# A change to a kernel

A Trainium2 kernel in raw Bass. Each change is traced through the code before it is run; then its result is given, and at the end why.

## The inputs

From the reference program:

~~~python
D_MODEL = 1024
BATCH = 1
SEQ = 256
DEPTH = 1
D_CONV = D_MODEL // 2
D_POOL = D_MODEL // 2
D_SC = D_MODEL // 2
CONV_A_K = 31
SC_K = 3
POOL_WINDOWS = (2, 4, 8, 16)
N_POOL_GROUPS = len(POOL_WINDOWS)
POOL_GROUP_DIM = D_POOL // N_POOL_GROUPS
POOL_OUT_DIM = D_MODEL // N_POOL_GROUPS
MAX_WINDOW = max(POOL_WINDOWS)
N_BRANCH = 3
PROJ_SPLITS = (D_CONV, 2 * D_CONV, 2 * D_CONV + D_POOL, 2 * D_CONV + D_POOL + D_SC,
               2 * D_CONV + D_POOL + 2 * D_SC, 2 * D_CONV + D_POOL + 3 * D_SC)
D_IN_PROJ = 2 * D_CONV + D_POOL + 3 * D_SC + N_BRANCH * D_MODEL
N_MEM = 256
XATTN_HEADS = 4
XATTN_HEAD_DIM = D_MODEL // XATTN_HEADS
MOE_GROUPS = 4
EXPERTS_PER_GROUP = 4
N_EXPERTS = MOE_GROUPS * EXPERTS_PER_GROUP
EXPERT_TOP_K = 2
D_EXPERT = D_MODEL // 4
EPS = 1e-6
GRID_W = 64
ATT_HEADS = 8
ATT_KV_HEADS = 2
ATT_HEAD_DIM = 64
ATT_Q_DIM = ATT_HEADS * ATT_HEAD_DIM
ATT_KV_DIM = ATT_KV_HEADS * ATT_HEAD_DIM
ATT_BLOCK = 128
ROPE_THETA = 10000.0
X_HEADS = 4
def setup_inputs(seed=0):
    out = dict(first_inputs(seed))
    for name, value in second_inputs(seed + 1).items():
        if name != "x":
            out[name + "_2"] = value
    return out
def setup_inputs(seed=0):
    import zlib
    import numpy as np
    out = dict(_drawn_inputs(seed))
    spreads = {}
    factors = {'pool_scale': 3.448,
     'norm_x_g': 8.0,
     'norm_mem_g': 3.503,
     'b_rg': 28.109,
     'b_re': 22.265,
     'q_norm_g_2': 8.0,
     'k_norm_g_2': 6.54,
     'conv_b_2': 3.912,
     'hg_lb_2': 2.778,
     'hg_out_norm_g_2': 3.006}
    for name, (base, spread) in spreads.items():
        noise = np.random.default_rng([zlib.crc32(name.encode()), seed]).standard_normal(out[name].shape)
        drawn = base * np.exp(spread * noise) if base else spread * noise
        out[name] = jnp.asarray(drawn.astype(out[name].dtype))
    for name, factor in factors.items():
        out[name] = (out[name] * factor).astype(out[name].dtype)
    return out
~~~

## The kernel

This version passes the check below. Parts that the changes do not touch are left out, as marked.

~~~python
from contextlib import ExitStack
import numpy as np
import concourse.bass as bass
from concourse import mybir
ALU = mybir.AluOpType
ACT = mybir.ActivationFunctionType
F32 = mybir.dt.float32
F32R = mybir.dt.float32r
BF16 = mybir.dt.bfloat16
I32 = mybir.dt.int32
AX_X = mybir.AxisListType.X
P = 128
T = 256
# ... lines 14 to 20 left out
UNITS = 4
EARLY = 2
SB = 3
STAT = 7
ACC = 4
# ... lines 26 to 29 left out
EXPERTS = 16
# ... lines 31 to 33 left out
QH = 8
# ... lines 35 to 46 left out
C_V2 = C_MOE + 3 * EXPERTS
# ... lines 48 to 79 left out
U_XO2 = U_ATT2 + 8
U_FFN = U_XO2 + 4
BY_COLUMNS = (7, 9)
# ... lines 83 to 92 stand in the diff
def slot_gate(p, i):
    return (0, 4, 1, 2 + i)[p]
def banks(p, i):
    return (4, 2, 4, 2 * i)[p]
FIRST_PASS = [sum(len(windows(p)) for p, _ in EXPERT_ORDER[:n]) for n in range(EXPERTS + 1)]
def gate_half(n):
# ... lines 99 to 110 stand in the diff
SUM_TILES = {0: (0, 2, 4, 6), 4: (0, 6), 5: (0, 2, 4, 6)}
def sum_tiles(k):
    return SUM_TILES.get(k, (0,))
# ... lines 114 to 121 left out
for _name, _n in (("mix_g", 8), ("pool_s", 8), ("x_g", 8), ("mem_g", 8), ("ffn_g", 8), ("f_g", 8),
# ... lines 123 to 127 left out
    _at += _n
# ... lines 129 to 131 left out
for _name, _n in (("ident", 128), ("rcnt", 4 * PADW), ("cos", T), ("sin", T), ("rot", 128),
# ... lines 133 to 135 left out
    _at += _n
# ... lines 137 to 139 left out
for _name, _n in (("slot", SLOTS), ("earlier", P), ("bias", 20), ("group", 4), ("tie", 4), ("row", 4)):
    MOE[_name] = _at
    _at += _n
NMOE = _at
def build(nc, stream, xt_in, memt_in, mem2t_in, small_in, const_in, mask_in, router_in, moe_in, gain_in, out_rows):
    ctx = ExitStack()
    with ctx:
        def sb(name, shape, dt=F32):
            return ctx.enter_context(nc.sbuf_tensor(name, shape, dt))
        def sem(name):
            return ctx.enter_context(nc.semaphore(name))
        psum = ctx.enter_context(nc.psum_tensor("psum", [P, 8, 512], F32))
# ... lines 152 to 180 left out
        WORK = 12800
        ACT_AT = 8192
        PAIR = DK * T
        LINE = 512
        X_AT = WORK + 8
        HID_AT = WORK + LINE // 4 + 5 * T
        Y_AT = X_AT + 2 * PAIR
# ... lines 188 to 192 left out
        def at(name, start, shape, dt):
            return nc.alloc_sbuf_tensor_at(name, shape, dt, offset=area_at + 4 * start)
        work = at("work", 0, [P, WORK], F32)
        xh, xl = (at(n, X_AT + i * PAIR, [P, DK, T], F32R) for i, n in enumerate(("xh", "xl")))
        yh, yl = (at(n, Y_AT + i * PAIR, [P, DK, T], F32R) for i, n in enumerate(("yh", "yl")))
        ypair = at("ypair", Y_AT, [P, 2 * PAIR], F32)
        slots = at("slots", 0, [P, 2, DK, SLOTS], F32R)
# ... lines 200 to 205 stand in the diff
        def f32(ap):
            return ap.bitcast(F32)
        def mc(name, n, i=0):
            return moe_const[:, MOE[name] + i:MOE[name] + i + n]
# ... lines 210 to 215 left out
        class Region:
            def __init__(self, start=0):
                self.at = start
            def __call__(self, *dims):
# ... lines 220 to 225 left out
                elif len(dims) == 3:
# ... lines 227 to 266 left out
        both = r(2, 2 * T)
# ... lines 268 to 353 left out
        half_done = sem("half_done")
# ... lines 355 to 366 left out
        x_new = sem("x_new")
# ... lines 368 to 431 left out
        gathered = sem("gathered")
        gather_act = sem("gather_act")
        gate_step = sem("gate_step")
# ... lines 435 to 440 stand in the diff
        low_copied = sem("low_rows_copied")
        both_added = sem("both_rows_added")
        hid_made = sem("hid_made")
# ... lines 444 to 446 left out
        y_hi = sem("y_hi")
        y_split = sem("y_split")
# ... lines 449 to 495 left out
            def upto(self, c):
                while self.next <= min(c, HALVES - 1):
                    self.issue(self.next, 0)
                    self.skip_to(self.next + 1)
# ... lines 500 to 518 left out
        def others_gathered(j):
            return 4 + OTHER_ORDER.index(j) + 1
        def other_by_act(j):
            return j < 8 or j % 2 == 0
        def other_taken(j):
            mine = [x for x in OTHER_ORDER if other_by_act(x) == other_by_act(j)]
            return 2 + mine.index(j) + 1
        def in_attention_order(heads, group, turn, out):
            for h in range(group):
                turn(h)
            for g in range(0, heads, group):
                if g + group < heads:
                    turn(g + group)
                out(g)
                for h in range(g + group + 1, min(g + 2 * group, heads)):
                    turn(h)
        def turn_units(u, heads, group, between=None):
            seq = []
            in_attention_order(heads, group, lambda h: seq.extend(["turn"] + ["between"] * (between[h] if between else 0)),
# ... lines 538 to 546 left out
        def _(sp):
            group_at = {}
            def load(c):
                if c in MOE_HALVES:
                    p, h = MOE_HALVES[c]
# ... lines 552 to 566 left out
            for c in range(RAW, HALVES):
                b = c - RAW
                if b in NATIVE:
                    sp.wait_ge(half_done, b + 1)
# ... lines 571 to 580 left out
        def _(pe):
# ... lines 582 to 601 left out
            def project(n, x):
                u = units.take()
                free_bank(u)
                for j in range(2):
                    c = 2 * n + j
                    wait_split(c)
                    columns(psum[:, u % UNITS, j * T:(j + 1) * T], SLOT[c], x).then_inc(half_done, 1)
            def project_rows(n, x):
                u = units.take()
                free_bank(u)
                for j in range(2):
                    c = 2 * n + j
                    wait_split(c)
                    for t in range(TT):
                        q = slice(t * P, (t + 1) * P)
                        for kk in range(DK // 2):
                            k = j * DK // 2 + kk
                            w = slice(kk * 256, (kk + 1) * 256)
                            last = three(psum[:, u % UNITS, t * 256:(t + 1) * 256], x[0][:, k, q], x[1][:, k, q],
                                         wh[:, SLOT[c], w], wl[:, SLOT[c], w], k == 0 and t == 0, k == DK - 1,
                                         skip_group_check=True)
                    last.then_inc(half_done, 1)
            def project_two(n, x, ready):
                u0 = units.take(2)
                free_bank(u0 + 1)
                for i, m, end in ((0, 0, 1), (1, 0, 1), (2, 0, 1), (0, 1, 2), (1, 1, 2), (2, 1, 2), (3, 0, 2),
# ... lines 628 to 638 left out
                    if m == 3:
                        last.then_inc(half_done, 1)
# ... lines 641 to 650 left out
            def native_two(n, u0):
# ... lines 652 to 668 left out
                for i in range(4):
                    if i == 1:
                        pe.wait_ge(x_new, 4 * 6)
# ... lines 672 to 676 left out
                    last.then_inc(half_done, 1)
            def project_mix_two(n):
# ... lines 679 to 695 left out
                for i in range(4):
# ... lines 697 to 701 left out
                    product(i, (2, 3), stop=True).then_inc(half_done, 1)
            def two_units(n, x, u0, wait_tile=None):
                def part(m, end=None):
# ... lines 705 to 707 left out
                    for i in range(4):
# ... lines 709 to 718 left out
                        if end == 4:
                            last.then_inc(half_done, 1)
# ... lines 721 to 763 left out
            def attention(base, heads, group, scores, values, between=None):
# ... lines 765 to 789 left out
                def out(g):
                    u = units.take()
                    free_bank(u)
                    pe.wait_ge(copied, base + g + group)
# ... lines 794 to 801 left out
                def rest():
# ... lines 803 to 823 left out
            def project_native(n, x, tile_ready=None, between=None):
                u = units.take()
                free_bank(u)
                for j in range(2):
# ... lines 828 to 839 left out
                    last.then_inc(half_done, 1)
                    if between and j == 0:
                        between()
            def native_rows(n, x, u):
                products = [(j, t, kk) for j in range(2) for t in range(TT) for kk in range(DK // 2)]
                def part(start, stop):
                    if start == 0:
                        free_bank(u)
                    for j, t, kk in products[start:stop]:
# ... lines 849 to 851 left out
                        last = matmul(psum[:, u % UNITS, t * 256:(t + 1) * 256], x[:, k, t * P:(t + 1) * P],
                                      raw[:, c % RAW, kk * 256:(kk + 1) * 256], k == 0 and t == 0, k == DK - 1,
                                      skip_group_check=True)
                        if t == TT - 1 and kk == DK // 2 - 1:
                            last.then_inc(half_done, 1)
# ... lines 857 to 890 left out
            for m in range(4):
                u = units.take()
                free_bank(u)
                for j in range(2):
                    last = matmul(psum[:, u % UNITS, j * T:(j + 1) * T],
                                  raw[:, (2 * C_POOL + 1) % RAW, m * 256 + j * P:m * 256 + (j + 1) * P], pT[:, m, :], True, True)
                    if m == 3:
                        last.then_inc(half_done, 1)
                if m < 3:
                    last.then_inc(pool_full, 1)
            for m in range(4):
                for i, (high, low, ready) in enumerate(((cy_h, cy_l, c_split), (ay_h, ay_l, a_split))):
# ... lines 903 to 907 left out
                    for j in range(2):
                        for k in range(4):
                            w = slice(k * 256 + j * P, k * 256 + (j + 1) * P)
                            last = three(psum[:, u % UNITS, j * T:(j + 1) * T], wh[:, SLOT[c], w], wl[:, SLOT[c], w],
                                         high[:, k, :], low[:, k, :], k == 0, k == 3)
                    last.then_inc(half_done, 1)
# ... lines 914 to 921 left out
            early, rest = attention(0, 4, 1, cross_scores, cross_values)
# ... lines 923 to 925 left out
            rest()
# ... lines 927 to 929 left out
            def key(start, stop):
                for i in range(start, stop):
# ... lines 932 to 937 left out
                    if k == DK - 1:
                        last.then_inc(half_done, 1)
# ... lines 940 to 962 left out
            def turn_x(t):
                q = slice(t * P, (t + 1) * P)
                for k in range(DK):
                    out = psum[:, turn_bank(t) + k // 4, (k % 4) * P:(k % 4 + 1) * P]
                    matmul(out, xh[:, k, q], ident_r[:], k % 4 == 0, False, skip_group_check=True)
                    last = matmul(out, xl[:, k, q], ident_r[:], False, True, skip_group_check=True)
# ... lines 969 to 975 left out
            matmul(psum[:, STAT, 0:4], mc("earlier", P), ohg[:, 0, :], True, True)
            matmul(psum[:, STAT, 4:8], ones, ohg[:, 0, :], True, False)
            matmul(psum[:, STAT, 4:8], mc("earlier", P), ohg[:, 1, :], False, True)
# ... lines 979 to 996 left out
            def gather_other(j):
                if j >= 4:
                    pe.wait_ge(gather_act if other_by_act(j - 4) else gather_dve, other_taken(j - 4))
                elif j == 3:
                    pe.wait_ge(gather_dve, 2)
                elif j == 0:
                    pe.wait_ge(act_free, act_count(U_K2))
                k = j // 2
                x = (turn_h, turn_l)[j % 2]
                for t in range(TT):
                    last = matmul(psum[:, j % 4, 0:SLOTS - P], x[:, t, k * P:(k + 1) * P], slot_of[:, t, P:SLOTS],
                                  t == 0, t == TT - 1)
                last.then_inc(gathered, 1)
            def gates_and_others():
                gather_other(3)
                for t in range(TT):
                    matmul(psum[:, 4, t * P:(t + 1) * P], dest[:, t:t + 1].to_broadcast([P, P]), ident, True, True)
                gather_other(0)
                pe.wait_ge(gates_ready, 1)
                for w in range(4):
# ... lines 1017 to 1021 left out
                    if w:
                        gather_other(w + 3)
                gather_other(7)
            pe.wait_ge(slot_rest, TT)
            gather_other(1)
            gather_other(2)
# ... lines 1028 to 1040 stand in the diff
                        if h == 3 and p == 3 and w == 3:
                            last.then_inc(first_done, 1)
                        for kk in range(2):
                            k = 2 * h + kk
                            col = slice(kk * 512, (kk + 1) * 512)
                            if p == 0:
                                last = two_products(psum[:, 6 + q % 2, :], slots[:, 0, k, 0:P],
                                                    wh[:, SLOT[c], col], wl[:, SLOT[c], col], k == 0, k == DK - 1)
                            else:
                                last = three(psum[:, 6 + q % 2, :], slots[:, 0, k, w * P:(w + 1) * P],
                                             slots[:, 1, k, w * P:(w + 1) * P], wh[:, SLOT[c], col], wl[:, SLOT[c], col],
                                             k == 0, k == DK - 1)
                    last.then_inc(half_done, 1)
            def turn_hidden(n, i=0):
                q = FIRST_PASS[n] + i
                rows = FEW if EXPERT_ORDER[n][0] == 0 else P
                pe.wait_ge(hid_made, q + 1)
                for f in range(2):
                    last = nc.tensor.transpose(psum[:, 6 + q % 2, f * P:f * P + rows],
                                               hid[0:rows, q % 2, f * P:(f + 1) * P], ident[0:rows, 0:rows])
                last.then_inc(hid_turned, 1)
            def expert_down(n, fs):
                p, j = EXPERT_ORDER[n]
                if n == 0:
                    pe.wait_ge(gates_taken, 1)
# ... lines 1066 to 1072 stand in the diff
                        for h in range(2):
                            col = slice(h * 512, (h + 1) * 512)
                            start, stop = j == 0 and f == 0 and p != 1, j == 3 and f == 1 and p != 1
                            if p == 0:
                                last = two_products(psum[:, banks(p, i) + h, :], hid_h[:, q % 4, f, :],
                                                    wh[:, SLOT[c], col], wl[:, SLOT[c], col], start, stop)
                            else:
                                last = three(psum[:, banks(p, i) + h, :], hid_h[:, q % 4, f, :], hid_l[:, q % 4, f, :],
# ... lines 1081 to 1120 stand in the diff
                def product(a, t, k, tok, w, c, half):
                    return matmul(psum[:, ACC + 2 * tok + half, :], a[:, t % 2, k, tok * P:(tok + 1) * P],
                                  w[:, SLOT[c], half * 512:(half + 1) * 512], False, False, skip_group_check=True)
                def down(c0, t, i):
# ... lines 1125 to 1135 left out
                    for k in range(2):
# ... lines 1137 to 1140 left out
                        last.then_inc(half_done, 1)
# ... lines 1142 to 1158 left out
                def turn_residual():
                    pe.wait_ge(x_new, 4 * 6)
# ... lines 1161 to 1166 left out
                def step(t, i):
                    c0 = 2 * (first_chunk + 2 + 3 * t)
                    for q in range(2):
                        u = u0 + 2 * t + q
                        pe.wait_ge(unit_free, i * UNITS + freed(U_FFN) + u - UNITS + 1 - U_FFN + q)
                        for j in range(2):
                            c = c0 + 2 * q + j
                            pe.wait_ge(low_ready, i * per_pass + split_count(c))
                            columns(psum[:, u % UNITS, j * T:(j + 1) * T], SLOT[c], xg).then_inc(half_done, 1)
# ... lines 1176 to 1187 left out
            pe.wait_ge(x_new, 12)
# ... lines 1189 to 1192 left out
            def level(i):
                h = 2 ** (i - 1) if i else 0
                for hp in range(2):
# ... lines 1196 to 1200 left out
                    for hd in (2 * hp, 2 * hp + 1):
                        for c in range(2):
# ... lines 1203 to 1205 left out
                            elif i < 8:
# ... lines 1207 to 1265 left out
            def fill(i, tokens=(0, 1)):
# ... lines 1267 to 1271 left out
                elif j == 0:
# ... lines 1273 to 1278 left out
                else:
                    for t in tokens:
                        for kk in range(DK // 2):
                            k = j * DK // 2 + kk
                            last = matmul(psum[:, STAT, t * 256:(t + 1) * 256], x[:, k, t * P:(t + 1) * P],
                                          raw[:, c % RAW, kk * 256:(kk + 1) * 256], k == 0 and t == 0, k == DK - 1,
                                          skip_group_check=True)
                if tokens[-1] == TT - 1:
                    last.then_inc(half_done, 1)
# ... lines 1288 to 1325 left out
            early, rest = attention(4, QH, 2, gqa_scores, gqa_values, beside_attention)
# ... lines 1327 to 1351 left out
            early, rest = attention(12, 4, 1, cross_scores, cross_values)
# ... lines 1353 to 1364 left out
        def _(act):
# ... lines 1366 to 1399 left out
            def out_units(k, chunk, unit, gain_name, beyond):
                for m in range(4):
                    high.upto(min(2 * (chunk + m) + 5, 2 * chunk + 7) if m < 3 else beyond)
                    act.wait_ge(half_done, 2 * (chunk + m) + 2)
# ... lines 1404 to 1406 left out
            def next_input(n, k, name, base):
                for m in range(4):
                    q = slice(2 * m, 2 * m + 2)
                    act.wait_ge(x_new, base + m + 1)
# ... lines 1411 to 1416 left out
            def round_high(c, i):
                act.wait_ge(landed[c % RAW], i * PASS_LANDED + 16 * (c // RAW + 1))
                if SLOT_BEFORE[c] is not None:
                    act.wait_ge(half_done, i * PASS + (SLOT_BEFORE[c] + 1))
                nc.scalar.copy(wh[:, SLOT[c], :], raw[:, c % RAW, :]).then_inc(hi_ready, 1)
            high = Splitter(round_high)
            def after(n):
                high.upto(2 * n + 1 + SPLIT)
# ... lines 1425 to 1430 left out
            high.upto(4)
# ... lines 1432 to 1434 left out
            high.upto(5)
# ... lines 1436 to 1442 left out
            def from_unit(n, u, out, f=ACT.Copy):
                after(n)
                act.wait_ge(half_done, 2 * n + 2)
# ... lines 1446 to 1464 left out
            def split_memory(i, pair, parts=range(4)):
                act.wait_ge(memn_ready, i + 1)
                for m in parts:
                    q = slice(2 * m, 2 * m + 2)
                    nc.scalar.copy(pair[:, q, :], memn[:, i, q, :]).then_inc(mem_hi, 1)
            act.wait_ge(half_done, 2 * C_K1)
            split_memory(0, xh)
# ... lines 1472 to 1485 left out
            high.upto(2 * C_MERGE + 1)
# ... lines 1487 to 1544 left out
            high.upto(2 * (C_MERGE + 3) + 1)
            from_unit(C_V1B, 43, vm[:, :, 768:1024])
            for n in range(C_WO, C_Q1):
                after(n)
                square_part(3, n - C_WO, xT, x_new, 0)
# ... lines 1550 to 1560 left out
            for n in range(C_XO1, C_K2):
                high.upto(min(2 * n + 5, 2 * C_K2 - 1))
                square_part(4, n - C_XO1, xT, x_new, 4)
# ... lines 1564 to 1577 left out
            def hidden_high(n, i=0):
                q = FIRST_PASS[n] + i
                rows = FEW if EXPERT_ORDER[n][0] == 0 else P
                act.wait_ge(hid_turned, q + 1)
                nc.scalar.copy(hid_h[:, q % 4, :, 0:rows],
# ... lines 1583 to 1589 stand in the diff
                                       psum[:, banks(p, i) + h, :].rearrange("p (o s) -> p o s", o=4)
                                       ).then_inc(y_hi, 1)
            def take_key(m):
                act.wait_ge(half_done, 2 * (C_K2 + m) + 2)
                nc.scalar.copy(kT[:, 2 * m:2 * m + 2, :], unit_view(U_K2 + m)).then_inc(act_free, 1)
            def take_first(i):
                act.wait_ge(gathered, i + 1)
                out, got = first_view(i)
                nc.scalar.copy(out, got).then_inc(gather_act, 1)
            def take_other(j):
                act.wait_ge(gathered, others_gathered(j))
                out, got = other_view(j)
                nc.scalar.copy(out, got).then_inc(gather_act, 1)
# ... lines 1603 to 1608 left out
            high.upto(2 * C_MOE)
# ... lines 1610 to 1612 left out
            high.upto(2 * C_MOE + 2)
            take_first(2)
            high.upto(2 * C_MOE + 3)
            take_key(0)
            take_other(1)
            take_other(2)
# ... lines 1619 to 1634 stand in the diff
                    expert_silu(FIRST_PASS[n + 1] - 1)
                high.upto(gate_half(n) + 7)
                if p == 0:
                    few_silu(q, j)
                if n == 0:
                    for i in range(4, 8):
                        take_other(i)
# ... lines 1642 to 1660 stand in the diff
                last = 2 * (first_chunk + 2 + 3 * (count - 1)) + 3
                assert high.next == 2 * (first_chunk + 2) + 4, (high.next, first_chunk)
                whole = passes if last < HALVES else passes - 1
# ... lines 1664 to 1666 left out
                high.skip_to(2 * (first_chunk + 2) + 4 + PASS * whole)
                for t in range(2 * whole, count - 1):
                    step(t, 0)
                high.skip_to(2 * (first_chunk + 2 + 3 * (count - 1)) + 4)
            squares(5, xT, x_new, 8)
# ... lines 1672 to 1676 left out
            for m in range(4):
                square_part(6, m, xT, x_new, 12)
# ... lines 1679 to 1707 left out
            def take_fill(n):
                act.wait_ge(half_done, 2 * (C_FILL + n) + 2)
# ... lines 1710 to 1722 left out
            def beside_attention(h):
# ... lines 1724 to 1727 left out
                elif h == 4:
                    high.upto(2 * C_WO2 + 1)
                elif h == 6:
# ... lines 1731 to 1733 left out
                    high.upto(2 * C_WO2 + 3)
# ... lines 1735 to 1751 left out
            high.upto(2 * C_Q2 + 3)
            next_input(0, 8, "pre_x_g", 16)
            act.wait_ge(half_done, 2 * C_V2B + 2)
# ... lines 1755 to 1765 left out
            high.upto(2 * C_FFN + 6)
# ... lines 1767 to 1789 left out
            high.upto(2 * C_FFN + 7)
# ... lines 1791 to 1797 left out
            for t in range(TT):
                for h in range(2):
                    m = 2 * t + h
                    act.wait_ge(sum_done, 4 + m + 1)
                    fn(sq_flat[:, 512 * m:512 * (m + 1)], psum[:, ACC + m, :], ACT.Square,
# ... lines 1803 to 1851 left out
        def _(dve):
# ... lines 1853 to 1860 left out
            def tt(out, a, b, op):
                return v.tensor_tensor(out, a, b, op)
# ... lines 1863 to 1865 left out
            rest = Splitter(subtract)
            def full(n):
                rest.upto(2 * n + 3)
                dve.wait_ge(half_done, 2 * n + 2)
# ... lines 1870 to 1895 left out
            def residual(chunk, name):
                for m in range(4):
# ... lines 1898 to 1905 left out
                    tt(q, unit_view(u), q, ALU.add).then_inc(x_new, 1)
# ... lines 1907 to 1910 left out
                    dve.wait_ge(x_new, upd[0])
# ... lines 1912 to 2026 left out
            def split_memory(i, h, l, parts=range(4)):
                for m in parts:
                    q = slice(2 * m, 2 * m + 2)
                    dve.wait_ge(mem_hi, 4 * i + m + 1)
                    last = tt(l[:, q, :], memn[:, i, q, :], f32(h[:, q, :]), ALU.subtract)
                    if m == 3:
                        last.then_inc(mem_split, 1)
# ... lines 2034 to 2073 left out
            for m in range(4):
# ... lines 2075 to 2083 left out
                tt(yl[:, q, :], merged[:, q, :], f32(yh[:, q, :]), ALU.subtract).then_inc(merged_ready, 1)
# ... lines 2085 to 2099 left out
            def attention(base, heads, group, scale, take_out, between=None, ahead=None):
# ... lines 2101 to 2127 left out
                def out(g):
                    dve.wait_ge(o_done, base + g + group)
# ... lines 2130 to 2136 left out
                def rest():
# ... lines 2138 to 2142 left out
                    in_attention_order(heads, group, turn, out)
                return (early, rest, invert) if between else (early, rest)
            def cross_out(h, u):
                q = slice(2 * h, 2 * h + 2)
                link(v.tensor_copy(yh[:, q, :], unit_view(u)))
                return tt(yl[:, q, :], unit_view(u), f32(yh[:, q, :]), ALU.subtract)
# ... lines 2149 to 2152 left out
            early, later = attention(0, 4, 1, 1.0 / 16, cross_out, ahead=lambda i: rest.upto(2 * C_XO1 + 2 + i))
# ... lines 2154 to 2177 left out
            for t in range(TT):
                last = v.scalar_tensor_tensor(lt[:, t, :], psum[:, 6, 20 * t:20 * (t + 1)], cols[:, 1, t:t + 1],
                                              mc("bias", 20), ALU.mult, ALU.add)
# ... lines 2181 to 2184 left out
            link(tt(eqp[:], lt[:, :, 0:4], b4(gmx[:]), ALU.is_equal))
            link(tt(eqp[:], eqp[:], prio, ALU.mult))
            link(v.tensor_reduce(eqm[:], eqp[:], AX_X, ALU.max))
            tt(ohg[:], eqp[:], b4(eqm[:]), ALU.is_equal).then_inc(groups_ready, 1)
# ... lines 2189 to 2197 left out
            link(v.scalar_tensor_tensor(size, count, 4.0, mc("tie", 4), ALU.mult, ALU.add))
# ... lines 2199 to 2201 left out
            link(tt(larger[:], mc("group", 4).unsqueeze(2).to_broadcast([P, 4, 4]),
                    rank.unsqueeze(1).to_broadcast([P, 4, 4]), ALU.is_equal))
            link(tt(larger[:], larger[:], mc("group", 4).unsqueeze(1).to_broadcast([P, 4, 4]), ALU.mult))
# ... lines 2205 to 2209 left out
            link(v.tensor_scalar(second, rank, 1.0, over, ALU.is_equal, ALU.mult))
            v.tensor_scalar(shared[:, 0:1], mc("row", 1, 3), over, None, ALU.is_lt)
            v.tensor_scalar(shared[:, 1:2], mc("row", 1, 3), over, None, ALU.is_ge)
# ... lines 2213 to 2217 left out
            for t in range(TT):
                v.tensor_scalar(slot_of[:, t, 0:P], mc("slot", P), dest[:, t:t + 1], None,
                                ALU.is_equal).then_inc(slot_ready, 1)
# ... lines 2221 to 2223 left out
            for t in range(TT):
                v.tensor_scalar(slot_of[:, t, P:SLOTS], mc("slot", SLOTS - P, P), dest[:, t:t + 1], None,
                                ALU.is_equal).then_inc(slot_rest, 1)
            def take_first(i):
                dve.wait_ge(gathered, i + 1)
                out, got = first_view(i)
                v.tensor_copy(out, got).then_inc(gather_dve, 1)
            def take_other(j):
                dve.wait_ge(gathered, others_gathered(j))
                out, got = other_view(j)
                v.tensor_copy(out, got).then_inc(gather_dve, 1)
            def best(values, top, chosen):
                link(v.tensor_reduce(top[:], values[:], AX_X, ALU.max))
                link(tt(eqp[:], values[:], b4(top[:]), ALU.is_equal))
                link(tt(eqp[:], eqp[:], prio, ALU.mult))
                link(v.tensor_reduce(eqm[:], eqp[:], AX_X, ALU.max))
                link(tt(chosen[:], eqp[:], b4(eqm[:]), ALU.is_equal))
# ... lines 2241 to 2245 left out
            rest.upto(2 * C_MOE)
            take_first(1)
            rest.upto(2 * C_MOE + 2)
            take_first(3)
            rest.upto(2 * C_MOE + 3)
# ... lines 2251 to 2276 left out
            def hidden_low(n, i=0):
                q = FIRST_PASS[n] + i
                few = EXPERT_ORDER[n][0] == 0
                turned = psum[:, 6 + q % 2, 0:T].rearrange("p (f s) -> p f s", f=2)
                dve.wait_ge(hid_hi, q + 1)
                if few:
                    low = tt(hid_h[:, q % 4, :, FEW:P], turned[:, :, 0:FEW], f32(hid_h[:, q % 4, :, 0:FEW]), ALU.subtract)
                else:
                    low = tt(hid_l[:, q % 4], turned, f32(hid_h[:, q % 4]), ALU.subtract)
                low.then_inc(hid_split, 1)
# ... lines 2287 to 2309 stand in the diff
                    dve.wait_ge(silu_done, q + 1)
                    if p == 0:
                        made = v.scalar_tensor_tensor(hid[0:FEW, q % 2, :], both[0:FEW, q % 2, T:2 * T],
                                                      gslot[0:FEW, g, j:j + 1], sg[0:FEW, q % 2, :], ALU.mult, ALU.mult)
                    else:
                        made = v.scalar_tensor_tensor(hid[:, q % 2, :], psum[:, 6 + q % 2, T:2 * T],
# ... lines 2316 to 2339 stand in the diff
                passes = (count - 1) // 2
                assert rest.next == 2 * (first_chunk + 2) + ahead, (rest.next, first_chunk)
                last = 2 * (first_chunk + 2 + 3 * (count - 1)) + 3
# ... lines 2343 to 2348 left out
                in_loop[0], in_loop[1] = before + 2 * whole, 0
                rest.skip_to(2 * (first_chunk + 2) + ahead + PASS * whole)
                return whole
# ... lines 2352 to 2358 stand in the diff
            recip(5)
            dve.wait_ge(rstd_ready, 6)
            for m in range(4):
# ... lines 2362 to 2364 left out
                last.then_inc(x_new, 1)
                upd[0] += 1
                dve.wait_ge(x_new, upd[0])
                gain("pre_mix_g", m)
                if m < 2:
                    rest.upto(2 * C_WIN2 + 2 + m)
# ... lines 2371 to 2411 left out
            for n, j0 in enumerate((4, 0, 2)):
# ... lines 2413 to 2415 left out
                row = psum[:, u % UNITS, 0:w * T].rearrange("p (a t) -> p a t", a=w)
                v.scalar_tensor_tensor(aqn[:, j0:j0 + w, :], row, sm("q_g" if j0 < 4 else "k_g"), aqk[:, j0:j0 + w, :],
# ... lines 2418 to 2420 left out
            for n, j0 in enumerate((4, 0, 2)):
# ... lines 2422 to 2425 left out
                row = psum[:, u % UNITS, 0:w * T].rearrange("p (a t) -> p a t", a=w)
                if n:
                    dve.wait_ge(roped, n)
                if j0 < 4:
                    tt(rtmp[:, 0:w, :], row, sin, ALU.mult).then_inc(unit_free, 1)
                    link(tt(aqk[:, j0:j0 + w, :], aqn[:, j0:j0 + w, :], cos, ALU.mult))
                    dve.wait_ge(unit_free, freed(u + 1))
                else:
                    tt(rtmp[:, 0:w, :], row, sin, ALU.mult)
# ... lines 2435 to 2475 left out
            def collect(i):
                if i:
                    dve.wait_ge(unit_free, freed(collected[0]))
                for hp in range(2):
# ... lines 2480 to 2489 left out
                    elif i < 8:
# ... lines 2491 to 2495 left out
            def split_mix(m):
                q = slice(2 * m, 2 * m + 2)
                dve.wait_ge(unit_free, freed(units.n))
                link(v.tensor_copy(yh[:, q, :], mix2[:, q, :]))
                tt(yl[:, q, :], mix2[:, q, :], f32(yh[:, q, :]), ALU.subtract).then_inc(mix_split, 1)
            def beside_attention(h):
# ... lines 2502 to 2509 left out
                if h == 5:
# ... lines 2511 to 2515 left out
                    rest.upto(2 * C_WO2 + 1)
# ... lines 2517 to 2528 left out
                if h == 7:
                    for hp in range(2):
# ... lines 2531 to 2538 left out
                        tt(yl[:, p, :], q, f32(yh[:, p, :]), ALU.subtract).then_inc(rec_ready, 1)
# ... lines 2540 to 2559 left out
            def post(k, y, taken, first, name=None, weights=None):
                n = BY_COLUMNS.index(k)
                row = psum[:, STAT, 0:T]
# ... lines 2563 to 2569 left out
                for m in range(4):
                    q = slice(2 * m, 2 * m + 2)
                    dve.wait_ge(taken, first + m)
                    if name and m == 0:
# ... lines 2574 to 2577 left out
                        v.nop().then_inc(x_new, 1)
                    else:
                        link(tt(y[:, q, :], y[:, q, :], two(row), ALU.mult))
                        tt(xT[:, q, :], xT[:, q, :], y[:, q, :], ALU.add).then_inc(x_new, 1)
# ... lines 2582 to 2624 left out
            def ffn_pad(f, half, c, i):
                u = U_FFN + 2 * f + half
                dve.wait_ge(half_done, i * PASS + (c + 2))
# ... lines 2628 to 2680 left out
    def put(name, a, at=0):
# ... lines 2682 to 2715 left out
    def units(at, w, order, c0=0, cut=halves):
# ... lines 2717 to 2745 left out
        both = np.concatenate([a["w_e_gate"][0, e], a["w_e_up"][0, e]], axis=1)
# ... lines 2747 to 2754 left out
    def put(name, x, at=0):
# ... lines 2756 to 2814 left out
~~~

## The check

Each version is built for the chip and then run in the instruction-level simulator with its race detector on. The run must end, and the outputs must be finite and agree with the reference within bounds. A version can fail by a data race, a semaphore race, a deadlock, NaN or inf, wrong values, a read of memory that it has not written, or a refusal by the build. The simulator fills memory that was never written with NaN and refuses most reads of bytes that still belong to an earlier tile.

## Change 1, to the kernel above

~~~diff
--- before.py
+++ after.py
@@ -83,10 +83,13 @@
 ACT_UNITS = frozenset((*range(3, 8), *range(10, 31), 43, U_K2, *range(U_WO2, U_V2B + 1), *range(U_XO2, U_FFN)))
 EXPERT_ORDER = tuple((p, j) for p, j in (
     (0, 0), (0, 1), (3, 0), (0, 2), (1, 0), (3, 1), (0, 3), (1, 1),
-    (1, 2), (3, 2), (1, 3), (2, 0), (2, 1), (2, 2), (2, 3), (3, 3)))
+    (1, 2), (3, 2), (1, 3), (2, 0), (2, 1), (3, 3), (2, 2), (2, 3)))
 SLOTS = 4 * P
 FEW = P // 2
-MEMORY_PARTS = (4, 5, 8, 9)
+MEMORY_PARTS = {5: (0, 1), 9: (2, 3)}
+SUMS = {0: 9, 3: 15, 2: 16}
+SUM_ORDER = (0, 2, 3, 1)
+SCATTER = (0, 3, 6, 7)
 OTHER_ORDER = (1, 2, 3, 0, *range(4, 16))
 def windows(p):
     return ((0,), (3,), (1,), (2, 3))[p]
@@ -99,12 +102,20 @@
     return 2 * C_MOE + (6 * n - 2 if n else 0)
 def down_half(n):
     return 2 * C_MOE + (6 * n + 8 if n < EXPERTS - 1 else 6 * n + 4)
+def mixed(n):
+    return EXPERT_ORDER[n][0] == 0 and n > 1 and EXPERT_ORDER[n - 1][0] == 3
+def gate_at(n, h):
+    return gate_half(n) + h + (1 if mixed(n) and h > 1 else 0)
+def down_at(n, f):
+    if n + 1 < EXPERTS and mixed(n + 1):
+        return gate_half(n + 1) + 2 + 3 * f
+    return down_half(n) + f
 MOE_HALVES = {}
 for _n, (_p, _j) in enumerate(EXPERT_ORDER):
     for _h in range(4):
-        MOE_HALVES[gate_half(_n) + _h] = (_p, 6 * _j + _h)
+        MOE_HALVES[gate_at(_n, _h)] = (_p, 6 * _j + _h)
     for _h in range(2):
-        MOE_HALVES[down_half(_n) + _h] = (_p, 6 * _j + 4 + _h)
+        MOE_HALVES[down_at(_n, _h)] = (_p, 6 * _j + 4 + _h)
 assert sorted(MOE_HALVES) == list(range(2 * C_MOE, 2 * C_V2))
 def act_count(u):
     return sum(x in ACT_UNITS for x in range(u + 1))
@@ -200,6 +211,7 @@
         turn_h, turn_l = (at(n, Y_AT + i * PAIR, [P, TT, D], F32R) for i, n in enumerate(("turn_h", "turn_l")))
         back = at("back", X_AT, [P, 4, T], F32R)
         hid_h, hid_l = (at(n, HID_AT + i * 1024, [P, 4, 2, P], F32R) for i, n in enumerate(("hid_h", "hid_l")))
+        dest_row = at("dest_row", X_AT + 3584, [P, T], F32)
         ident_r = at("ident_r", 11584, [P, P], F32R)
         act_h, act_l = (at(n, ACT_AT + i * 4 * T, [P, 2, 2, T], F32R) for i, n in enumerate(("act_h", "act_l")))
         router_h, router_l = (at(n, 10240 + i * DK * 20, [P, DK, 20], F32R) for i, n in enumerate(("router_h", "router_l")))
@@ -435,6 +447,7 @@
         gates_summed = sem("gates_summed")
         gates_taken = sem("gates_taken")
         slot_rest = sem("slot_rest")
+        back_ready = sem("back_ready")
         lsel_ready = sem("lsel_ready")
         gather_dve = sem("gather_dve")
         silu_done = sem("silu_done")
@@ -1028,13 +1041,16 @@
             def two_products(out, a, b_h, b_l, start, stop):
                 matmul(out, a, b_h, start, False)
                 return matmul(out, a, b_l, False, stop)
-            def up_and_gate(n):
+            def up_and_gate(n, hs=range(4)):
                 p, _ = EXPERT_ORDER[n]
-                for h in range(4):
-                    c = gate_half(n) + h
+                for h in hs:
+                    c = gate_at(n, h)
                     wait_split(c)
                     if n == 0:
                         pe.wait_ge((gather_act, gather_dve)[h % 2], 1 + h // 2)
+                    elif n == 2:
+                        pe.wait_ge(gather_act, other_taken(4 * h + 2))
+                        pe.wait_ge(gather_dve if h > 1 else gather_act, other_taken(4 * h + 3))
                     for q, w in enumerate(windows(p), FIRST_PASS[n]):
                         if h == 0 and q >= 2:
                             pe.wait_ge(hid_split, q - 1)
@@ -1066,7 +1082,7 @@
                 elif p == 2 and j == 0:
                     pe.wait_ge(y_split, 1)
                 for f in fs:
-                    c = down_half(n) + f
+                    c = down_at(n, f)
                     wait_split(c)
                     for i, q in enumerate(range(FIRST_PASS[n], FIRST_PASS[n + 1])):
                         pe.wait_ge(hid_split, q + 1)
@@ -1081,40 +1097,51 @@
                                              wh[:, SLOT[c], col], wl[:, SLOT[c], col], start, stop)
                     last.then_inc(half_done, 1)
             def scatter(w):
-                pe.wait_ge(y_split, max(w + 1, 2))
+                pe.wait_ge(y_split, max(SUM_ORDER.index(w) + 1, 3))
                 for o in range(DK):
-                    out = psum[:, ACC + o // 2, (o % 2) * T:(o % 2 + 1) * T]
+                    out = psum[:, SCATTER[o // 2], (o % 2) * T:(o % 2 + 1) * T]
                     for h in range(2):
                         last = matmul(out, slots[:, h, o, w * P:(w + 1) * P], back[:, w, :],
-                                      w == 0 and o % 2 == 0 and h == 0, w == 3 and h == 1, skip_group_check=True)
-                    if w == 3 and o % 2:
+                                      w == SUM_ORDER[0] and o % 2 == 0 and h == 0, w == SUM_ORDER[3] and h == 1,
+                                      skip_group_check=True)
+                    if w == SUM_ORDER[3] and o % 2:
                         last.then_inc(sum_done, 1)
             for n in range(EXPERTS):
                 p = EXPERT_ORDER[n][0]
-                if n == 2:
-                    pe.wait_ge(gather_act, other_taken(14))
-                    pe.wait_ge(gather_dve, other_taken(15))
-                up_and_gate(n)
                 if n == 0:
+                    up_and_gate(0)
                     gates_and_others()
                 elif n == 1:
+                    up_and_gate(1)
                     turn_hidden(0)
                     for j in range(8, 12):
                         gather_other(j)
-                    expert_down(0, (0,))
-                    for j in range(12, 16):
-                        gather_other(j)
+                    expert_down(0, (0, 1))
                     turn_hidden(1)
-                    expert_down(0, (1,))
+                elif mixed(n):
+                    up_and_gate(n, (0, 1))
+                    expert_down(n - 1, (0,))
+                    up_and_gate(n, (2, 3))
+                    expert_down(n - 1, (1,))
+                    turn_hidden(n)
                 else:
-                    expert_down(n - 1, (0,) if p else (0, 1))
+                    if n == 2:
+                        up_and_gate(2, (0,))
+                        for j in range(12, 16):
+                            gather_other(j)
+                        up_and_gate(2, (1, 2, 3))
+                    else:
+                        up_and_gate(n)
+                    few = EXPERT_ORDER[n - 1][0] == 0
+                    expert_down(n - 1, (0, 1) if few else (0,))
                     turn_hidden(n)
-                    if p:
+                    if not few:
                         expert_down(n - 1, (1,))
                     if p == 3:
                         turn_hidden(n, 1)
             expert_down(EXPERTS - 1, (0, 1))
-            for w in range(4):
+            pe.wait_ge(back_ready, 1)
+            for w in SUM_ORDER:
                 scatter(w)
             def steps(first_chunk, count, per_pass):
                 u0 = units.n
@@ -1583,7 +1610,7 @@
                                psum[:, 6 + q % 2, 0:T].rearrange("p (f s) -> p f s", f=2)[:, :, 0:rows]
                                ).then_inc(hid_hi, 1)
             def sum_high(p, n):
-                act.wait_ge(half_done, down_half(n) + 2)
+                act.wait_ge(half_done, down_at(n, 1) + 1)
                 for i, w in enumerate(windows(p)):
                     for h in range(2):
                         nc.scalar.copy(slots[:, 0, 4 * h:4 * h + 4, w * P:(w + 1) * P],
@@ -1619,16 +1646,25 @@
             fn(spare[:, 1:2], eps[:], ACT.Silu)
             for n, (p, j) in enumerate(EXPERT_ORDER):
                 q = FIRST_PASS[n]
+                if n in MEMORY_PARTS:
+                    high.upto(gate_half(n) + 4)
+                    split_memory(1, yh, MEMORY_PARTS[n])
+                for group, when in SUMS.items():
+                    if n == when:
+                        sum_high(group, max(i for i in range(n) if EXPERT_ORDER[i][0] == group))
                 if n == 0:
                     high.upto(gate_half(n) + 5)
                     take_other(3)
                     take_other(0)
-                else:
-                    high.upto(gate_half(n) + 6)
+                elif n == 2:
+                    high.upto(gate_half(n) + 4)
+                    take_other(12)
+                    take_other(14)
+                high.upto(gate_half(n) + 6)
                 if p == 3:
                     act.wait_ge(first_done, j + 1)
                     expert_silu(q)
-                act.wait_ge(half_done, gate_half(n) + 4)
+                act.wait_ge(half_done, gate_at(n, 3) + 1)
                 if p == 0:
                     copy_low(q, j)
                 else:
@@ -1642,19 +1678,15 @@
                     high.upto(gate_half(n) + 9)
                     hidden_high(0)
                 elif n == 1:
-                    for i in range(8, 16, 2):
-                        take_other(i)
+                    take_other(8)
+                    take_other(10)
                 if n:
                     hidden_high(n)
                 high.upto(gate_half(n) + 8)
                 if p == 3:
                     hidden_high(n, 1)
                 high.upto(gate_half(n) + 9)
-                if n and EXPERT_ORDER[n - 1] in ((0, 3), (2, 3)):
-                    sum_high(EXPERT_ORDER[n - 1][0], n - 1)
-                if n in MEMORY_PARTS:
-                    split_memory(1, yh, (MEMORY_PARTS.index(n),))
-            sum_high(3, EXPERTS - 1)
+            sum_high(2, EXPERTS - 1)
             high.upto(2 * C_V2 + 3)
             def loop_steps(first_chunk, count, step):
                 passes = (count - 1) // 2
@@ -2287,23 +2319,34 @@
             def sum_low(p):
                 for i, w in enumerate(windows(p)):
                     for h in range(2):
-                        dve.wait_ge(y_hi, 2 * w + h + 1)
+                        dve.wait_ge(y_hi, 2 * SUM_ORDER.index(w) + h + 1)
                         q = slots[:, :, 4 * h:4 * h + 4, w * P:(w + 1) * P]
                         last = tt(q[:, 1], psum[:, banks(p, i) + h, :].rearrange("p (o s) -> p o s", o=4),
                                   f32(q[:, 0]), ALU.subtract)
                     last.then_inc(y_split, 1)
             for n, (p, j) in enumerate(EXPERT_ORDER):
                 q0 = FIRST_PASS[n]
+                if n in MEMORY_PARTS:
+                    rest.upto(gate_half(n) + 4)
+                    split_memory(1, yh, yl, MEMORY_PARTS[n])
+                for group, when in SUMS.items():
+                    if n == when:
+                        sum_low(group)
+                if n == 2:
+                    rest.upto(gate_half(n) + 4)
+                    take_other(13)
+                    take_other(15)
                 rest.upto(gate_half(n) + 5)
                 if p == 0:
                     add_rows(q0, j)
                 if n == 0:
+                    rest.upto(gate_half(n) + 7)
                     dve.wait_ge(gates_summed, 1)
                     slot_gates = psum[:, 4, T:T + 16].rearrange("p (w e) -> p w e", w=4)
                     for i in range(2):
                         v.tensor_scalar(gslot[:, 3 + i, :], slot_gates[:, 3, :], shared[:, i:i + 1], None, ALU.mult)
                     link(v.tensor_copy(gslot[:, 0:3, :], slot_gates[:, 0:3, :]))
-                if p == 0 and n > 1:
+                elif p == 0:
                     rest.upto(gate_half(n) + 6)
                 for i, q in enumerate(range(q0, FIRST_PASS[n + 1])):
                     g = slot_gate(p, i)
@@ -2316,24 +2359,23 @@
                                                       gslot[:, g, j:j + 1], sg[:, q % 2, :], ALU.mult, ALU.mult)
                     made.then_inc(hid_made, 1)
                 if n == 0:
-                    for w in range(4):
-                        last = v.tensor_scalar(back[:, w, :], psum[:, 4, 0:T], mc("row", 1, w), None, ALU.is_equal)
-                    last.then_inc(gates_taken, 1)
+                    v.tensor_copy(dest_row[:], psum[:, 4, 0:T]).then_inc(gates_taken, 1)
                     rest.upto(gate_half(n) + 9)
                 elif n == 1:
-                    for i in range(9, 16, 2):
-                        take_other(i)
+                    take_other(9)
+                    take_other(11)
                 rest.upto(gate_half(n) + 6)
                 if p == 3:
                     hidden_low(n)
                 rest.upto(gate_half(n) + 7)
                 hidden_low(n, 1 if p == 3 else 0)
                 rest.upto(gate_half(n) + 9)
-                if n and EXPERT_ORDER[n - 1] in ((0, 3), (2, 3)):
-                    sum_low(EXPERT_ORDER[n - 1][0])
-                if n in MEMORY_PARTS:
-                    split_memory(1, yh, yl, (MEMORY_PARTS.index(n),))
-            sum_low(3)
+                if n == 2:
+                    dve.wait_ge(gates_taken, 1)
+                    for w in range(4):
+                        last = v.tensor_scalar(back[:, w, :], dest_row[:], mc("row", 1, w), None, ALU.is_equal)
+                    last.then_inc(back_ready, 1)
+            sum_low(2)
             units.take(1)
             assert units.n == U_V2, units.n
             def loop_steps(first_chunk, count, one, ahead):
@@ -2352,7 +2394,7 @@
             for m in range(4):
                 dve.wait_ge(sum_done, m + 1)
                 q = xT[:, 2 * m:2 * m + 2, :]
-                tt(q, psum[:, ACC + m, :].rearrange("p (j t) -> p j t", j=2), q, ALU.add).then_inc(x_new, 1)
+                tt(q, psum[:, SCATTER[m], :].rearrange("p (j t) -> p j t", j=2), q, ALU.add).then_inc(x_new, 1)
             upd[0] += 4
             rest.upto(2 * C_WIN2)
             copy_unit(C_V2, v_dst(0))
~~~

### Trace

1. The diff, in order.
   - Constants: EXPERT_ORDER moves (3,3) from place 15 to 13. MEMORY_PARTS becomes {5:(0,1), 9:(2,3)}. SUMS, SUM_ORDER and SCATTER are new.
   - `mixed`, `gate_at`, `down_at`: half positions in MOE_HALVES.
   - `dest_row`: [P,256] F32 at X_AT+3584. `back_ready`: a new semaphore.
   - PE: `up_and_gate` takes `hs` and gains waits for n==2; `expert_down` uses `down_at`; `scatter` writes banks 0, 3, 6, 7 in order 0, 2, 3, 1; the expert loop is reordered.
   - ACT: `sum_high` wait, placement of sums and memory splits, take_other(12) and (14) moved to n==2.
   - DVE: the mirror of these, `dest_row` copy, `back` made at n==2, residual add from SCATTER banks.

2. Half positions. New order: n=0 (0,0), 1 (0,1), 2 (3,0), 3 (0,2), 4 (1,0), 5 (3,1), 6 (0,3), 7 (1,1), 8 (1,2), 9 (3,2), 10 (1,3), 11 (2,0), 12 (2,1), 13 (3,3), 14 (2,2), 15 (2,3). `mixed` needs p==0 after p==3: n=3 and n=6. With B=2*C_MOE, gate_half(3)=B+16: gates at +16, +17, +19, +20; down of 2 at +18, +21. Formerly down_half(2)=B+20, +21 and gates +16 to +19. The set {16..21} is unchanged, so the assert holds. PE order at n=3 is gates 0,1; down f=0; gates 2,3; down f=1, which is +16 to +21 ascending. For n=6, base B+34, the same holds.

3. Normal PE order. At n=2, gates B+10..13, then down_half(1)=B+14, +15. At n=4, gates +22..25, down_half(3)=+26, +27. For n=1, gates +4..7, down_half(0)=+8, +9. `half_done` therefore counts in stream order. ACT's wait `gate_at(n,3)+1` equals +21 for n=3, the fourth gate half; `down_at(n,1)+1` equals down_half+2 in the ordinary case. Both are exact.

4. Can PE at n=3 wait on ACT work that itself waits on PE? down f=0 of n=2 needs `hid_split` for q=2 and 3 (FIRST_PASS: 0,1,2,4,5,6,8,...). Expert 2's `turn_hidden(2)` and `turn_hidden(2,1)` were issued at n=2, and both engines finish hidden work for n=2 before n=3. In `up_and_gate(3)` q=4: `hid_split >= 3` is met by q=2. Splits: ACT reaches gate_half(3)+6 exclusive or inclusive; `upto(c)` is inclusive, so +22 is attempted, whose slot predecessor is a hidden line. SLOT_BEFORE follows the slot ring. The n=3 position wants halves to +20 split, and `upto(gate+6)` goes further than needed, waiting only on earlier halves if the ring is about 8 or more. DVE's `rest.upto(gate+5)` covers +21. The old code had ACT at gate+6 at this same point, while PE then needed only gates through +19. Round of +22 waits for slot reuse; the old code did that before the fourth gate half's wait as well. The ring depth SPLIT and SLOT are left out, but the half that frees the slot may be the difference. The suspicion does not lead to a cycle.

5. Bank use: banks(p,i) gives p=0 banks 4,5; p=1 banks 2,3; p=2 banks 4,5; p=3 banks 0,1 and 2,3.
   Windows: p=0 is (0,), p=1 is (3,), p=2 is (1,), p=3 is (2,3). So p=1 and p=3 i=1 share banks 2,3 for window 3, accumulated as one group: `start ... p != 1`, so p=3 j=0 (n=2) starts and p=3 j=3 stops. Order now: p=3 j=3 is n=13, after p=1's last at n=10. Its first is n=2, before p=1's first at n=4, and its down runs at n=3, before down(4) at n=5. The last write to banks 2,3 is down of 13, so the stop falls last.

6. Sums. SUMS: group 0 at n==9 with last expert 6; group 3 at n==15 with last expert 13; group 2 at the end. Group p=0 down of 6 runs at PE n=7 (positions B+44,45 = gate_half(7)=B+40, +4). ACT at n=9 waits for it, already past. p=2's first down(11) runs at PE n=12, waiting `y_split >= 1`, which DVE posts at n=9. No cycle. Group 3 at n=15: down(13) runs at PE n=14 with f=0, turn_hidden(14), f=1. ACT at n=15 waits for B+6*13+9=gate_half(14)+5 done, all before PE's n=15. Its f=1 needs down half 13's split: ACT did `upto(gate_half(14)+9)`, fine.

7. Does `y_hi` agree? Order of sum_high: window 0 (2 incs), windows 2,3 (4), window 1 (2). sum_low waits 2*index+h+1: w=0 gives 1,2; w=2 gives 3,4; w=3 gives 5,6; w=1 gives 7,8. `y_split` increments once per window: 0→1, 2→2, 3→3, 1→4. Scatter waits max(index+1,3). It matches.

8. Does sum_high overwrite slots that gate products still read? slots window w is read by up_and_gate of group p. Window 0 readers end at n=6. Windows 2,3 readers end at n=13 (p=3), n=10 (p=1). Window 1 readers at n=15 touch only window 1. sum_high(3) at n=15 writes columns 2P..4P while PE reads P..2P. sum_high(2) at the end waits for the last down. Disjoint.

9. Scatter's banks: 0, 3, 6, 7 instead of 4..7. The first scatter (w=0) waits y_split>=3, so windows 0, 2 and 3 are taken from banks 4,5 (old), 0,1 and 2,3. Banks 0 and 3 are free. Banks 6,7: expert 15's hidden, q=19, bank 7; q=18, bank 6. They are read by hidden_low (hid_split 20 waited by the last down) and by hidden_high before it. The silu and gate reads precede hid_made. So all readers ended before expert_down(15). Bank 4,5 remains for window 1's sum, while scatter of 0,2,3 proceeds; hence the new set. Window 1's scatter waits y_split 4.

10. What next writes banks 0 and 3 after the scatter? Units use `u % UNITS`, banks 0..3. After MoE, the C_V2 unit U_V2 lands at bank U_V2 % 4. `project` takes `free_bank(u)`, which waits on the `unit_free`/`act_free` of u-4, not on `sum_done` readers. The old scatter sat in 4..7, outside units. DVE adds bank 0 at m=0, then 3, 6, 7, posting `x_new`, and only then `copy_unit(C_V2, v_dst(0))`. PE's next work is native or memory projection of V2 from memory, which could start without waiting x_new (`split_memory` 1 fed by MEMORY_PARTS). If U_V2 % 4 is 0 or 3, PE would overwrite the sums.

11. U_V2 value: `units.take(1); assert units.n == U_V2` in DVE shows some take before U_V2. U_K2 is taken by `take_key(0)`, the only call; gather_other's `j==0` waits `act_count(U_K2)` before using bank 0, so U_K2 lies in bank 0. Then U_K2+1 is in bank 1, and `units.take(1)` skips exactly one unit. That gives U_V2 = U_K2+1 ≡ 1 mod 4 if K2 has one unit, as the single call `take_key(0)` suggests. So U_V2 sits in bank 1 and U_V2+1 in bank 2. Whether the take is fresh or the key's is on unprinted lines, yet `units.take(1)` and the choice SCATTER = (0,3,6,7), avoiding 1 and 2, fit V2's two units in banks 1 and 2. The next units after them need x_new (`pe.wait_ge(x_new, 12)`), by which time m=0..3 were read.

12. `dest_row` at X_AT+3584 words, 256 words, ending at X_AT+3840. `back` is [P,4,T] at X_AT, 1024 words. X_AT=12808; HID_AT=12800+128+1280=14208=X_AT+1400. hid_h occupies X_AT+1400..2424, hid_l ..3448. dest_row begins at 3584, so no overlap with these; Y_AT is X_AT+4096. Another dweller of 3448..4096: xl tail (X_AT+2048..4096) as F32R input; the base of the `Region` tiles r(...) such as `both` lies in elided lines. HID_AT allows 5*T words before it, at X_AT+120..1400, where `back` lies too (already in the passing version). xl's readers, the last of them turn_x, all come before gathers; DVE writes dest_row after gates_summed, posted by PE after those.

13. `back` is written at X_AT while xh was there; timing is now later. DVE previously built back at n=0 from PSUM bank 4. What occupies X_AT..X_AT+1024 at n=0..2? Nothing new is introduced by a later write. `gates_taken` posted by the copy: PE's expert_down(0) waits it before writing bank 4. gslot's copy also reads bank 4, and precedes it on DVE's queue with increments only on the later instruction; the VectorE runs in order, and gslot copy is linked.

14. `dve.wait_ge(gates_taken, 1)` before reading dest_row covers the same-engine hazard, which the Trainium skill says needs a semaphore. `back_ready` follows the fourth is_equal on in-order DVE; PE waits once before scatter.

15. Gathers: PE n=1 issues others 8..11, n=2 issues 12..15 after h=0. gather_other(j) uses bank j%4: 0..3, and waits other_taken(j-4). Banks 0..3 at this time: expert_down(0) writes 4,5 only; n=2's down first writes 0..3 at n=3. Those wait hid_split from DVE/ACT after taking 12..15: ACT takes 12,14 at n=2 before hidden_high(2), DVE 13,15 before hidden_low(2). Order of takes: ACT 8,10,12,14; DVE 9,11,13,15, consistent.

16. up_and_gate(2) waits: h=0 gather_act other_taken(2), and other_taken(3) on act; h=1: other_taken(6), (7) on ACT since j<8; h=2: (10) ACT, (11) DVE; h=3: (14),(15). k=2h, 2h+1 correspond to j=4h..4h+3. Complete; j=0 is placed in OTHER_ORDER after 1,2,3, so other_taken(3) does not cover j=0, whose take is position 4. Slots high of k=0 is j=0, low j=1, k=1 j=2,3. ACT order at n=0: take_other(3), then take_other(0). n=2's h=0 waits for max(2+2, 2+3)=5, while j=0's is 6. Is this covered otherwise? gather_other(4), issued in PE by gates_and_others, waits `other_taken(0)`=6 before any of this. It closes.

17. The ACT side at n==2: `high.upto(gate_half(2)+4)` =B+14 must not wait for PE's h=3, because h=3 needs the takes that follow it on ACT. Rounding B+14 waits slot reuse; ring depth is elided. Formerly n==0 rounded gate_half+5 before anything of n=0, and n==1 to gate_half(1)+6. At PE h=0 of n=2, halves through B+10 are done, B+11 and B+12 can be done up to h=2 needing only ACT 10/DVE 11. B+14 needs the half one ring earlier, at most B+10 if the ring is four or more. No cycle.

18. Memory split at n=5 and 9: yh is at Y_AT, which is also turn_h's place [P,2,1024]; read by gathers through 15 at n=2. ACT at n=5 has passed n=3's waits on later PE. turn_l at Y_AT+2048 is yl likewise. `split_memory` waits `memn_ready` and mem_hi 4*1+m+1: parts ascend, fine.

19. DVE at n=0 adds `rest.upto(gate_half(0)+7)` before gates_summed; low split of B+7 waits hi_ready B+7. ACT at n=0 rounds only to B+7 by `gate_half(n)+7` after its half_done wait; PE posts those halves independent of DVE hid_made. At n==1, `elif p == 0` now does upto gate+6, ACT having done +6 before copy_low(1). Fine.

20. No fault is established. The riskiest access is scatter into unit banks 0 and 3, closed by y_split>=3 before it and by V2's units falling in banks 1 and 2 after it, with elided unit placement inferred from `units.take(1)` and act_count(U_K2). The forecast is a pass.

Verdict before the run: it passes the check (chance of passing: 77 in 100).

### Result

The version passed the check. It also gave the right result on a Trainium2 chip.

## Why change 1 passed

A near version failed with a data race:

~~~text
PsumBankConflict: PSUM bank conflict (core 0): Activation READ(psum) and the earlier PE WRITE(psum) both use PSUM bank 4, partitions 0-31, and nothing orders them: the earlier instruction is PE instruction #3176 and engine Activation is only synchronized with PE instructions through #3157.
Prior Instruction I-4958 :  PE Matmult out=[dt.float32@psum_set+2304:[[4096, 128], [1, 256]]] in=[dt.float32r@back_58_set+512:[[1024, 128], [1, 256]], dt.float32r@slots_55_set+768:[[8192, 128], [1, 128]]] start_tensor_calc=False stop_tensor_calc=False tile_size=(128, 128) tile_position=(0, 0) 
[cut]
~~~

From that version to this one:

~~~diff
--- before.py
+++ after.py
@@ -90,4 +90,5 @@
 SUMS = {0: 9, 3: 15, 2: 16}
 SUM_ORDER = (0, 2, 3, 1)
+SCATTER = (0, 3, 6, 7)
 OTHER_ORDER = (1, 2, 3, 0, *range(4, 16))
 def windows(p):
@@ -1097,7 +1098,7 @@
                     last.then_inc(half_done, 1)
             def scatter(w):
-                pe.wait_ge(y_split, SUM_ORDER.index(w) + 1)
+                pe.wait_ge(y_split, max(SUM_ORDER.index(w) + 1, 3))
                 for o in range(DK):
-                    out = psum[:, ACC + o // 2, (o % 2) * T:(o % 2 + 1) * T]
+                    out = psum[:, SCATTER[o // 2], (o % 2) * T:(o % 2 + 1) * T]
                     for h in range(2):
                         last = matmul(out, slots[:, h, o, w * P:(w + 1) * P], back[:, w, :],
@@ -2394,5 +2395,5 @@
                 dve.wait_ge(sum_done, m + 1)
                 q = xT[:, 2 * m:2 * m + 2, :]
-                tt(q, psum[:, ACC + m, :].rearrange("p (j t) -> p j t", j=2), q, ALU.add).then_inc(x_new, 1)
+                tt(q, psum[:, SCATTER[m], :].rearrange("p (j t) -> p j t", j=2), q, ALU.add).then_inc(x_new, 1)
             upd[0] += 4
             rest.upto(2 * C_WIN2)
~~~

The likeliest place to break is the scatter start. It now begins while group 2's sum for window 1 is still in PSUM: `banks(2, 0)` is 4, so that sum fills banks 4 and 5. `SCATTER = (0, 3, 6, 7)` keeps the scatter out of both. Banks 0 and 3 hold the sums of windows 2 and 3. `max(SUM_ORDER.index(w) + 1, 3)` holds even the first scatter until three windows are split (0, 2, 3), so those banks are read out. Banks 6 and 7 are drained before the last `expert_down`, which waits for `hid_split` to reach 20.

The near version wrote `psum[:, ACC + o // 2, ...]`, banks 4 to 7. The PE write in its message starts at psum 2304, which is bank 4 plus 256, so o=1; `back` at 512 and `slots` at 768 give w=2, h=0. The Activation instruction is cut from the message, but its numbers fit the copy in `sum_high(2, EXPERTS - 1)`: #3176 is 19 after #3157, which is the 16 matmuls of w=0 and the third of w=2, so Activation was synchronized through the last matmul of `expert_down(EXPERTS - 1, (0, 1))` and no further. That copy waits for the last expert's half, and the scatter matmul came after it on PE, so nothing ordered the two.

The rule comes from the message and the Trainium skill's PSUM page: two engines on one bank and quadrant must be ordered.

The trace in hindsight. The forecast was right. Step 9 decided it, with step 7's order of splits. Recounted and correct: halves B+16 to B+21, `hid_split` 20, `dest_row` at X_AT+3584 after `hid_l` ends at 3448, and `other_taken(0)` = 6.

Some steps rest on left-out lines. Step 11 guesses that the V2 units fall in banks 1 and 2. Steps 4 and 17 assume a ring depth. Step 12 leaves the `Region` tiles open, and step 13 names xh at X_AT but does not say what else lies there at n=0 to 2. The passing run shows that none of them hid a fault that the simulator reports, and the chip run gave the right result; neither shows which bank U_V2 uses.

To carry over. When an accumulation is started before the last partial sum has been read out of PSUM, list the banks of that sum and of every earlier one, and check that each bank the new writes touch is either disjoint or behind the wait that follows its readers.
